# A change to a kernel

A Trainium2 kernel in raw Bass. Each change is traced through the code before it is run; then its result is given, and at the end why.

## The inputs

From the reference program:

~~~python
D_MODEL = 1024
BATCH = 1
SEQ = 512
DEPTH = 2
DEC_BATCH = 8
DEC_SEQ = 16
PAST_LEN = 1024
CHUNK = 64
N_HEADS = 16
HEAD_DIM = D_MODEL // N_HEADS
SB_BLOCK = 128
POOL_WINDOWS = (2, 4, 8, 16)
N_POOL_GROUPS = len(POOL_WINDOWS)
POOL_GROUP = D_MODEL // N_POOL_GROUPS
POOL_MAX = max(POOL_WINDOWS)
D_FF = ((8 * D_MODEL // 3 + 255) // 256) * 256
PLE_DIM = 256
N_POOL = (DEPTH + 1) // 2
N_SB = DEPTH // 2
ALPHA = (2.0 * DEPTH) ** 0.25
BETA = (8.0 * DEPTH) ** -0.25
LN_EPS = 1e-5
SB_SCALE = 1.0 / math.sqrt(HEAD_DIM)
kernel_name = "streaming_pool_stickbreak_hybrid"
_drawn_inputs = setup_inputs
def setup_inputs(seed: int = 0) -> dict:
    key = jax.random.key(seed)
    ks = jax.random.split(key, 20)
    nrm = jax.random.normal
    f32 = jnp.float32
    return {
        "x_prompt": nrm(ks[0], (BATCH, SEQ, D_MODEL), f32),
        "x_sample": nrm(ks[1], (DEC_BATCH, DEC_SEQ, D_MODEL), f32),
        "cache_k": nrm(ks[2], (N_SB, DEC_BATCH, PAST_LEN, N_HEADS, HEAD_DIM), f32),
        "cache_v": nrm(ks[3], (N_SB, DEC_BATCH, PAST_LEN, N_HEADS, HEAD_DIM), f32),
        "state_pool": nrm(ks[4], (N_POOL, DEC_BATCH, POOL_MAX - 1, D_MODEL), f32),
        "p_prompt": nrm(ks[5], (DEPTH, BATCH, SEQ, PLE_DIM), f32),
        "p_sample": nrm(ks[6], (DEPTH, DEC_BATCH, DEC_SEQ, PLE_DIM), f32),
        "ln_g": 1.0 + 0.02 * nrm(ks[7], (DEPTH, 4, D_MODEL), f32),
        "ln_b": 0.02 * nrm(ks[8], (DEPTH, 4, D_MODEL), f32),
        "ffn_w1": nrm(ks[9], (DEPTH, 2, D_MODEL, D_FF), f32) * D_MODEL ** -0.5,
        "ffn_w3": nrm(ks[10], (DEPTH, 2, D_MODEL, D_FF), f32) * D_MODEL ** -0.5,
        "ffn_w2": nrm(ks[11], (DEPTH, 2, D_FF, D_MODEL), f32) * (D_FF ** -0.5 * BETA),
        "pool_w": nrm(ks[12], (N_POOL, N_POOL_GROUPS, POOL_GROUP, POOL_GROUP), f32) * (POOL_GROUP ** -0.5 * BETA),
        "pool_scale": 1.0 + 0.02 * nrm(ks[13], (N_POOL, D_MODEL), f32),
        "sb_w_in": nrm(ks[14], (N_SB, D_MODEL, 3 * D_MODEL), f32) * D_MODEL ** -0.5,
        "sb_w_out": nrm(ks[15], (N_SB, D_MODEL, D_MODEL), f32) * (D_MODEL ** -0.5 * BETA),
        "ple_w_gate": nrm(ks[16], (DEPTH, D_MODEL, D_MODEL), f32) * D_MODEL ** -0.5,
        "ple_b_gate": 0.02 * nrm(ks[17], (DEPTH, D_MODEL), f32),
        "ple_w_proj": nrm(ks[18], (DEPTH, PLE_DIM, D_MODEL), f32) * (PLE_DIM ** -0.5 * BETA),
    }
def setup_inputs(seed=0):
    import zlib
    import numpy as np
    out = dict(_drawn_inputs(seed))
    spreads = {}
    factors = {'pool_scale': 23.673, 'ple_b_gate': 27.28}
    for name, (base, spread) in spreads.items():
        noise = np.random.default_rng([zlib.crc32(name.encode()), seed]).standard_normal(out[name].shape)
        drawn = base * np.exp(spread * noise) if base else spread * noise
        out[name] = __import__('jax').numpy.asarray(drawn.astype(out[name].dtype))
    for name, factor in factors.items():
        out[name] = (out[name] * factor).astype(out[name].dtype)
    return out
~~~

## The kernel

This version passes the check below. Parts that the changes do not touch are left out, as marked.

~~~python
from collections import namedtuple
from contextlib import ExitStack
import concourse.bass as bass
from concourse import mybir
P = 128
D_MODEL = 1024
SEQ = 512
DEPTH = 2
DEC_BATCH = 8
DEC_SEQ = 16
PAST = 1024
HEADS = 16
# ... lines 13 to 21 left out
TOKENS = SEQ + DEC_BATCH * DEC_SEQ
TILES = TOKENS // P
PROMPT_TILES = SEQ // P
DC = D_MODEL // P
# ... lines 26 to 33 left out
HT = TOKENS // 2
HC = DC // 2
HK = HC * P
QT = P // 2
ORDER = (4, 0, 1, 2, 3)
# ... lines 39 to 44 left out
ROUNDS = ((0, 2), (2, 4), (6, 4), (10, 4), (14, 4), (18, 4))
# ... lines 46 to 86 left out
def number_events():
# ... lines 88 to 91 left out
    count = {True: 0, False: 0}
    table = {}
    for k, key in enumerate(order):
        count[event_on_act(key[1])] += 1
# ... lines 96 to 101 stand in the diff
    def __init__(self, kind, layer, n=0, ln=None, then="none", halves=True):
        self.kind, self.layer, self.n = kind, layer, n
        self.ln, self.then, self.halves = ln, then, halves
        self.y0 = self.gate0 = self.norm0 = self.free0 = self.u0 = self.q0 = self.f = 0
        self.piece = {}
        self.item = {}
        self.prev = self.next = None
# ... lines 109 to 111 left out
Item = namedtuple("Item", "kind stage at slot col cols load")
def plan_stages():
    stages = [Stage("load", 0, then="blocks")]
# ... lines 115 to 130 left out
    def add_pieces(st, names):
        nonlocal pieces
        for name, bank in names:
            pieces += 1
            before = on_bank.get(bank, 0)
            on_bank[bank] = pieces
            st.piece[name] = (pieces, bank, before)
    for st, before in zip(stages, [None] + stages[:-1]):
        st.y0, st.gate0, st.norm0, st.free0 = y, gate, norm, free
        st.prev = before
        if before is not None:
            before.next = st
# ... lines 143 to 146 left out
        if st.kind in ("out", "embed"):
            y += 2 * TILES
            free += 6
        if st.kind == "embed":
            gate += 2 * TILES
            add_pieces(st, INPUT_PIECES)
        if st.kind == "pool":
            y += TILES
        if st.kind == "v":
            free += 6
# ... lines 157 to 163 stand in the diff
def count_lows(stages):
    count = {True: 0, False: 0}
    table = {}
    for st in stages:
        for name, (k, _, _) in st.piece.items():
# ... lines 169 to 172 left out
def plan_items(stages):
    items = []
    loads = []
    def add(st, kind, at, slot, load=None, col=0, cols=D_MODEL):
        st.item[kind, at] = len(items)
        items.append(Item(kind, st, at, SLOT[slot], col, cols, load))
    for st in stages:
        st.u0 = len(items)
        if st.kind == "ffn":
# ... lines 182 to 185 left out
            def first_diffs(q):
                add(st, "B", q, "cacc"[q] if q < 4 else "dc"[q % 2])
# ... lines 188 to 234 left out
def streaming_trunk(nc, x_prompt, x_sample, cache_k, cache_v, state_pool, p_prompt, p_sample, ln_g, ln_b, ffn_w1,
# ... lines 236 to 248 left out
    with ExitStack() as ctx:
        def sb(name, shape, dt=F32):
            return ctx.enter_context(nc.sbuf_tensor(name, shape, dt))
        def sem(name):
            return ctx.enter_context(nc.semaphore(name))
# ... lines 254 to 256 left out
        neg_ident = sb("neg_ident", [P, P], F32R)
# ... lines 258 to 282 left out
        xt_hi = place("xt", "xt_hi", [P, DC, TOKENS], F32R)
        xt_lo = place("xt", "xt_lo", [P, DC, TOKENS], F32R)
# ... lines 285 to 293 left out
        sums = place("work", "sums", [P, 3, HK], start=tmp_at + 3 * 4 * HT)
        sums3 = place("work", "sums3", [P, HK], start=t_at - 4 * HK)
        sums_right = place("work", "sums_right", [P, 4, HK], start=h_at + 8 * D_MODEL)
# ... lines 297 to 337 left out
        ps = ctx.enter_context(nc.psum_tensor("ps", [P, 8, 512], F32))
        const_step = sem("const_step")
        const_r = sem("const_r")
        x_loaded = [sem(f"x_loaded{t}") for t in range(TILES)]
# ... lines 342 to 368 left out
        quarter_copied = sem("quarter_copied")
        quarter_sums = sem("quarter_sums")
        quarter_hi = sem("quarter_hi")
        quarter_lo = sem("quarter_lo")
        o4_hi_done = sem("o4_hi_done")
# ... lines 374 to 379 stand in the diff
        eg_full = sem("eg_full")
        e_bias = sem("e_bias")
        e_sig = sem("e_sig")
# ... lines 383 to 387 left out
        x_norm = sem("x_norm")
        piece_full = sem("piece_full")
        piece_hi = sem("piece_hi")
        piece_lo = sem("piece_lo")
# ... lines 392 to 435 left out
        def load_source(key):
# ... lines 437 to 440 left out
            if kind == "down":
                r, k = at
                first, n = ROUNDS[r]
# ... lines 444 to 467 left out
        for n, (kind, st, at) in enumerate(loads):
# ... lines 469 to 493 left out
        for st in stages:
# ... lines 495 to 522 left out
        for u, item in enumerate(items):
            waits = []
            for col in range(item.col, item.col + item.cols, HK):
                before = holders.get((item.slot, col))
                if before is not None and freed[before] not in waits:
# ... lines 528 to 551 left out
        def token_operand(hl, c, t, blocks=True):
# ... lines 553 to 557 left out
        def hidden_operand(hl, c, t, blocks=True):
# ... lines 559 to 569 left out
        def pair_columns(b):
            return slice(QT + P * b, QT + P * (b + 1))
        low_at = count_lows(stages)
        def lowered(k):
            by_act, n = low_at[k]
# ... lines 575 to 580 stand in the diff
            return sums[:, k, :].rearrange("p (c n) -> p c n", n=P)[:, :, half * QT:(half + 1) * QT]
        def quarter_sum(k):
            return (sums[:, 2, :] if k < 2 else sums3[:, :])[:, (k % 2) * HC * QT:(k % 2 + 1) * HC * QT].rearrange(
                "p (c n) -> p c n", n=QT)
# ... lines 585 to 588 left out
        def quarter_operand(k, hl):
            if k == 0:
                return xt[hl][:, 0:HC, HT:HT + QT]
# ... lines 592 to 632 left out
        def attend(pe, split_of, feature_major, out_early):
            def mm(out, w, xx, start=False):
                return pe.matmul(out, w, xx, start=start, stop=True, skip_group_check=True)
# ... lines 636 to 676 left out
            def scores(i, u):
# ... lines 678 to 681 left out
                if UNITS[u][0] == "p":
# ... lines 683 to 686 left out
                    blocks = {0: [(4, 0), (3, P), (2, 2 * P)], 1: [(1, 0)], 2: [(0, 0)]}[part]
# ... lines 688 to 837 left out
        block = ctx.enter_context(nc.Block())
        @block.sync
        def _(sp):
# ... lines 841 to 851 left out
            def load_tile(t):
                sp.dma_start(x[:, t, :], xp[:, t, :] if t < PROMPT_TILES else xs).then_inc(x_loaded[t], 16)
# ... lines 854 to 865 left out
            def load_keys(sample):
                i, su = divmod(sample, 4)
                slot = sample % 2
                batch, blocks = sample_slices(su)
                for j in range(SB):
                    if sample >= 2:
                        sp.wait_ge(aux_full, event_at[(sample - 2) // 4, ("kT", (sample - 2) % 4, j)][0] + 1)
                    sp.dma_start(k_raw[:, slot, j], kc[:, batch + j, blocks, i * P:(i + 1) * P]).then_inc(k_loaded[slot], 16)
            def load_values(sample):
                i, su = divmod(sample, 4)
                slot = sample % 2
                batch, blocks = sample_slices(su)
                if sample >= 2:
                    sp.wait_ge(pv_done, NU * ((sample - 2) // 4) + SAMPLE_AT[(sample - 2) % 4] + 1)
                for j in range(SB):
                    sp.dma_start(v_raw[:, slot, j], vc[:, batch + j, blocks, i * P:(i + 1) * P]).then_inc(v_loaded[slot], 16)
# ... lines 882 to 905 left out
            for j, t in enumerate(ORDER):
                dst = y_prompt[0, t * P:(t + 1) * P, :] if t < PROMPT_TILES else y_sample.rearrange("b s d -> (b s) d")
                if j < TILES - 1:
                    sp.wait_ge(x_norm, last.norm0 + j + 1)
# ... lines 910 to 917 left out
        def _(pool):
# ... lines 919 to 932 left out
            def diffs(st, q):
                n = st.q0 + q
                pool.wait_ge(t13_done, n + 1)
                pool.tensor_tensor(t_buf[:, 1, :], raw_of(("up", st, q))[:, HK:], t_buf[:, 0, :],
                                   ALU.subtract).then_inc(t24_done, 1)
                pool.wait_ge(t24_done, 2 * n + 1)
                pool.tensor_tensor(t_buf[:, 3, :], raw_of(("gate", st, q))[:, HK:], t_buf[:, 1, :],
                                   ALU.subtract).then_inc(t24_done, 1)
            def quarter_of(st):
                f = st.next.f
                pool.wait_ge(quarter_copied, f + 1)
# ... lines 944 to 949 left out
                for k in range(3):
                    if st.kind == "load" and k == 1:
                        diffs(st.next, 0)
                    pool.wait_ge(quarter_hi, 3 * f + k + 1)
# ... lines 954 to 966 stand in the diff
                pool.tensor_tensor(sums_block(3), x[:, 0, 0:HK], x[:, 2, 0:HK], ALU.subtract).then_inc(sums_a, 1)
                pool.wait_ge(sums_a, 4 * f + 2)
                pool.tensor_tensor(sums_block(2), x[:, 0, HK:], sums_block(1), ALU.subtract).then_inc(sums_a, 1)
            def build_bands(st):
# ... lines 971 to 979 left out
                blocks = band.rearrange("p k t n -> p (k t) n")
# ... lines 981 to 983 left out
                pool.wait_ge(w_split, st.item["D", FC - 1] + 1)
# ... lines 985 to 1012 left out
            norms = [st for st in stages if st.ln is not None]
# ... lines 1014 to 1024 left out
                                    pattern=[[0, 3], [1, P]], channel_multiplier=-1))
            own = mask_f[:, 0, :].rearrange("p (b s) -> p b s", s=DEC_SEQ)
            link(pool.affine_select(out=own, in_=own, compare_op=ALU.is_ge, fill=MASKED, base=0,
                                    pattern=[[-DEC_SEQ, DEC_BATCH], [0, DEC_SEQ]], channel_multiplier=1))
# ... lines 1029 to 1035 stand in the diff
                        pool.wait_ge(x_norm, st.norm0)
                    load_gb(st)
                    for q in range(2, FC):
                        diffs(st, q)
                    if st.then == "window":
                        build_bands(st)
                    if st.next.kind == "embed":
                        pool.wait_ge(w_split, st.item["D", FC - 1] + 1)
                        load_p(st.layer)
                if st.kind == "pool":
                    window = st.prev
                    pool.wait_ge(x_norm, window.norm0 + ORDER.index(PROMPT_TILES) + 1)
# ... lines 1048 to 1052 left out
                    pool.wait_ge(x_norm, window.norm0 + ORDER.index(PROMPT_TILES - 1) + 1)
# ... lines 1054 to 1057 left out
                if st.kind == "embed":
# ... lines 1059 to 1061 left out
                    pool.wait_ge(x_norm, st.norm0)
# ... lines 1063 to 1118 left out
        @block.scalar
        def _(se):
            done = [0]
            def cvt_to(limit):
                while done[0] < min(limit, n_items):
                    u = done[0]
                    kind, st, at, slot, col, cols, key = items[u]
                    if u in pool_units:
                        se.wait_ge(w_scaled, pool_units.index(u) + 1)
                    elif kind in ("B", "D"):
                        se.wait_ge(t24_done, 2 * (st.q0 + at) + (1 if kind == "B" else 2))
                    else:
                        se.wait_ge(*loaded(key))
                    for free in slot_free[u]:
                        se.wait_ge(*free)
                    se.activation(ring[:, slot, 0, col:col + cols], conversion_source(u), ACT.Copy).then_inc(w_hi_done, 1)
                    done[0] += 1
            def deviation(st, j):
# ... lines 1137 to 1150 stand in the diff
                    return
                k, bank, _ = st.piece[f"x{j}"]
                by_act, n = low_at[k]
                if by_act:
                    se.wait_ge(piece_sub, n)
                    se.activation(piece_operand(st, ORDER[j], 1), piece_source(st, bank, ORDER[j]),
                                  ACT.Copy).then_inc(piece_lo_act, 1)
            def quarter_rounded(st):
                f = st.next.f
                se.wait_ge(*lowered(st.piece["x0"][0]))
                for k in range(3):
                    se.wait_ge(quarter_sums, 4 * f + (1, 3, 4)[k])
                    se.activation(quarter_operand(k, 0), quarter_parts(k), ACT.Copy).then_inc(quarter_hi, 1)
            def hi_sums12(st, b):
                k, bank, _ = st.piece["S12" + "ab"[b]]
                se.wait_ge(piece_full, k)
                cols = pair_columns(b)
                se.activation(xt_hi[:, 0:HC, HT + cols.start:HT + cols.stop],
                              ps[:, bank, :].rearrange("p (c t) -> p c t", t=P), ACT.Copy)
                se.activation(s_ops[:, 0, 0, :, cols], ps[:, bank + 1, :].rearrange("p (c t) -> p c t", t=P),
                              ACT.Copy).then_inc(piece_hi, 1)
            def hi_left43(st):
                k, bank, _ = st.piece["S43a"]
                se.wait_ge(piece_full, k)
                se.activation(s_ops[:, 1:3, 0, :, pair_columns(0)],
                              ps[:, bank:bank + 2, :].rearrange("p j (c t) -> p j c t", t=P),
                              ACT.Copy).then_inc(piece_hi, 1)
            def hi_right43(st, name):
                k, bank, _ = st.piece[name]
                n = ("S3b", "S4b").index(name)
                se.wait_ge(piece_full, k)
                se.activation(s_ops[:, 1 + n, 0, :, pair_columns(1)],
                              ps[:, bank + n, :].rearrange("p (c t) -> p c t", t=P), ACT.Copy).then_inc(piece_hi, 1)
            def hi_x22(st):
                k, bank, _ = st.piece["X22"]
                se.wait_ge(piece_full, k)
                se.activation(xt_hi[:, HC:DC, HT + QT:TOKENS].rearrange("p c (j t) -> p j c t", t=P),
                              ps[:, bank:bank + 2, :].rearrange("p j (c t) -> p j c t", t=P),
                              ACT.Copy).then_inc(piece_hi, 1)
            def p_hi_of(st, c):
                k, bank, _ = st.piece[f"p{c}"]
                se.wait_ge(piece_full, k)
                se.activation(p_hi[:, c, :], ps[:, bank:bank + 2, :].rearrange("p b n -> p (b n)")[:, 0:TOKENS],
                              ACT.Copy).then_inc(piece_hi, 1)
            def first_product(st, q):
                n = st.q0 + q
                se.wait_ge(p1_full, n + 1)
                se.wait_ge(g1_done, n)
                se.activation(c1, ps[:, up_bank(q), 0:HT], ACT.Copy).then_inc(c1_done, 1)
            def silu_of_first(st, q):
                n = st.q0 + q
                se.wait_ge(g1_done, n + 1)
                se.activation(gate_half(q, 0), gate_half(q, 0), ACT.Silu).then_inc(silu1_done, 1)
            def fifth_product(st, q):
# ... lines 1205 to 1207 left out
                se.activation(c5, ps[:, UP_BANK, 0:HT], ACT.Copy).then_inc(c5_done, 1)
            def common_sum(st, q):
# ... lines 1210 to 1212 left out
                se.activation(r_sum, ps[:, up_bank(q), 0:HT], ACT.Copy).then_inc(r_done, 1)
# ... lines 1214 to 1218 left out
            def hidden_hi(st, q):
# ... lines 1220 to 1223 left out
                r = max(r for r, (first, _) in enumerate(ROUNDS) if first <= q)
                if r:
                    se.wait_ge(acc_full, st.y0 + 2 * TILES * r)
                (prompt, sample), (of_prompt, of_sample) = hidden_parts(0, i), act_parts(q)
                se.activation(sample, of_sample, ACT.Copy)
                se.activation(prompt, of_prompt, ACT.Copy).then_inc(h_hi_done, 1)
# ... lines 1230 to 1249 stand in the diff
                fifth_product(st, 0)
                common_sum(st, 0)
                cvt_to(unit["D", 1] + 1)
# ... lines 1253 to 1255 left out
                cvt_to(unit["B", 2] + 1)
# ... lines 1257 to 1261 left out
                silu_of_first(st, 2)
# ... lines 1263 to 1289 left out
            def evacuate_event(key):
# ... lines 1291 to 1299 left out
                if name == "kT":
                    se.activation(kc_t[:, event[2]], src.rearrange("p (t n) -> p t n", n=P), ACT.Copy).then_inc(aux_free_act, 1)
                elif name == "kt4":
                    se.activation(k_tok[:, :, :], src.rearrange("p (t n) -> p t n", n=P),
                                  ACT.Copy).then_inc(aux_free_act, 1)
# ... lines 1305 to 1309 left out
            def attend_act():
# ... lines 1311 to 1317 left out
                def softplus_hi(i, u):
# ... lines 1319 to 1322 left out
                    se.activation(sp_hi[:, h, at:at + n], e_buf[:, g % 2, 0:n], ACT.Copy).then_inc(sp_hi_done, 1)
# ... lines 1324 to 1334 left out
                def split_o(c):
                    se.wait_ge(ot_act, c + 1)
                    se.activation(o_parts(0, c), o_source(c), ACT.Copy).then_inc(last_hi_done, 1)
                def turned(i, su, half):
                    evacuate_event((i, ("kT", su, 2 * half)))
                def save_prompt(i):
# ... lines 1341 to 1343 left out
                    se.activation(o_t[:, i, 0:PROMPT_TILES, :].rearrange("p t n -> p (t n)"), ps[:, 4, :],
                                  ACT.Copy).then_inc(ot_act, 1)
                def save_samples(i):
                    se.wait_ge(pv_done, NU * (i + 1))
                    se.activation(o_past[:, :, :], ps[:, 5, P:3 * P].rearrange("p (g n) -> p g n", g=2), ACT.Copy)
                    se.activation(o_t[:, i, PROMPT_TILES, :], ps[:, 5, 0:P], ACT.Copy).then_inc(past_saved, 1)
# ... lines 1350 to 1441 left out
            for st in stages:
                prev = st.prev
                if st.kind == "load":
                    se.preload_act_table(ACT.Silu)
                    hi(st, 0)
# ... lines 1447 to 1452 stand in the diff
                    block_products(st)
                    ahead = 2 if st.next.kind == "pool" else 4
                    first = st.next.u0
                    cvt_to(first + 1)
                    deviation(st, 0)
                    cvt_to(first + 2)
                    deviation(st, 1)
                    hi(st, 0)
                    cvt_to(first + min(ahead, 3))
                    low(st, 0)
# ... lines 1463 to 1465 left out
                    low(st, 1)
                    cvt_to(first + ahead)
                    hi(st, 2)
                    deviation(st, 4)
                if st.kind == "out":
# ... lines 1471 to 1473 left out
                    se.activation(xt4_hi[:, :, :], o_t[:, :, PROMPT_TILES, :], ACT.Copy).then_inc(o4_hi_done, 1)
# ... lines 1475 to 1545 left out
                if st.kind == "v":
                    low(prev, 2)
                    for n in range(2 * TILES):
                        dh, j = divmod(n, TILES)
                        se.wait_ge(v_full, n + 1)
                        se.activation(v_tok[:, 4 * dh:4 * dh + 4, ORDER[j], :],
                                      ps[:, n % 4, :].rearrange("p (c f) -> p c f", f=P), ACT.Copy).then_inc(v_done, 1)
# ... lines 1553 to 1566 left out
        def _(ve):
# ... lines 1568 to 1572 left out
            done = [0]
            def cvt_to(limit):
                while done[0] < min(limit, n_items):
                    u = done[0]
                    kind, st, at, slot, col, cols, key = items[u]
                    if u in pool_units:
                        ve.wait_ge(scale_loaded, 16)
                        ve.wait_ge(*loaded(key))
                        ve.tensor_tensor(raw_of(key), raw_of(key), scale_row, ALU.mult).then_inc(w_scaled, 1)
                    ve.wait_ge(w_hi_done, u + 1)
                    ve.tensor_tensor(ring[:, slot, 1, col:col + cols], conversion_source(u),
                                     ring[:, slot, 0, col:col + cols].bitcast(F32), ALU.subtract).then_inc(w_split, 1)
                    done[0] += 1
            def first_diffs(st, q):
                gate, up = ("gate", st, q), ("up", st, q)
                ve.wait_ge(*loaded(gate))
                ve.wait_ge(*loaded(up))
                a, b = raw_slot[load_at[gate]], raw_slot[load_at[up]]
                if st.q0 + q:
                    ve.wait_ge(w_split, (max(st.item["B", q - 1], st.item["D", q - 1]) if q else last_item_before(st, "D")) + 1)
                both = raw[:, a:b + 1:b - a, 0:HK] if b > a else raw[:, b:a + 1:a - b, 0:HK][:, ::-1, :]
                ve.tensor_tensor(t_buf[:, 0::2, :], raw_of(up).rearrange("p (k n) -> p k n", k=2), both,
                                 ALU.subtract).then_inc(t13_done, 1)
# ... lines 1596 to 1637 left out
            def centre(st, j):
# ... lines 1639 to 1641 left out
                ve.wait_ge(stat_done, st.norm0 + j + 1)
                ve.scalar_tensor_tensor(x[:, t, :], x[:, t, :], mv[:, t, 0:1], gains(st)[0][:, :],
                                        ALU.subtract, ALU.mult).then_inc(x_centred, 1)
            def rescale(st, j):
                t = ORDER[j]
                ve.wait_ge(std_done, st.norm0 + j + 1)
                link(ve.reciprocal(rstd[:, t:t + 1], std[:, t:t + 1]))
                ve.wait_ge(x_centred, st.norm0 + j + 1)
                ve.scalar_tensor_tensor(x[:, t, :], x[:, t, :], rstd[:, t:t + 1], gains(st)[1][:, :],
                                        ALU.mult, ALU.add).then_inc(x_norm, 1)
            def rescale_last(st, j):
                t = ORDER[j]
                ve.wait_ge(std_done, st.norm0 + j + 1)
                link(ve.reciprocal(rstd[:, t:t + 1], std[:, t:t + 1]))
                ve.wait_ge(x_centred, st.norm0 + j + 1)
# ... lines 1657 to 1666 left out
            def low(st, j):
                if st.then == "none":
                    return
                k, bank, _ = st.piece[f"x{j}"]
                t = ORDER[j]
                if low_at[k][0]:
                    return
                ve.wait_ge(piece_hi, k)
                ve.tensor_tensor(piece_operand(st, t, 1), piece_source(st, bank, t),
                                 piece_operand(st, t, 0).bitcast(F32), ALU.subtract).then_inc(piece_lo, 1)
            def low_sums12(st, b):
                k, bank, _ = st.piece["S12" + "ab"[b]]
                cols = pair_columns(b)
                right = slice(HT + cols.start, HT + cols.stop)
                ve.wait_ge(piece_hi, k)
                ve.tensor_tensor(xt_lo[:, 0:HC, right], ps[:, bank, :].rearrange("p (c t) -> p c t", t=P),
                                 xt_hi[:, 0:HC, right].bitcast(F32), ALU.subtract)
                ve.tensor_tensor(s_ops[:, 0, 1, :, cols], ps[:, bank + 1, :].rearrange("p (c t) -> p c t", t=P),
                                 s_ops[:, 0, 0, :, cols].bitcast(F32), ALU.subtract).then_inc(piece_lo, 1)
            def low_right43(st, name):
                k, bank, _ = st.piece[name]
                n = ("S3b", "S4b").index(name)
                cols = pair_columns(1)
# ... lines 1690 to 1692 left out
            def low_left43(st):
                k, bank, _ = st.piece["S43a"]
                cols = pair_columns(0)
                ve.wait_ge(piece_hi, k)
                ve.tensor_tensor(s_ops[:, 1:3, 1, :, cols], ps[:, bank:bank + 2, :].rearrange("p j (c t) -> p j c t", t=P),
                                 s_ops[:, 1:3, 0, :, cols].bitcast(F32), ALU.subtract).then_inc(piece_lo, 1)
            def low_x22(st):
                k, bank, _ = st.piece["X22"]
                lo, hi = (xx[:, HC:DC, HT + QT:TOKENS].rearrange("p c (j t) -> p j c t", t=P) for xx in (xt_lo, xt_hi))
# ... lines 1702 to 1719 stand in the diff
            def gate_of_first(st, q):
                n = st.q0 + q
                if n >= 2:
                    ve.wait_ge(h_lo_done, n - 1)
# ... lines 1724 to 1753 left out
                hi_prompt, hi_sample = hidden_parts(0, i)
                ve.tensor_tensor(sample, of_sample, hi_sample.bitcast(F32), ALU.subtract)
                ve.tensor_tensor(prompt, of_prompt, hi_prompt.bitcast(F32), ALU.subtract).then_inc(h_lo_done, 1)
            def block_products(st):
# ... lines 1758 to 1774 stand in the diff
                    pair_sums12(prev)
                    cvt_to(unit["C", 0] + 1)
                    gate_of_first(st, 0)
                    pair_sums43(prev)
                    cvt_to(unit["B", 0] + 1)
                    low_sums12(prev, 0)
                    gate_of_first(st, 1)
                    low_sums12(prev, 1)
                    low_left43(prev)
                    low_right43(prev, "S4b")
                    low_right43(prev, "S3b")
                    cvt_to(unit["D", 0] + 1)
                    first_diffs(st, 1)
                hidden_of_first(st, 0)
                cvt_to(unit["B", 1] + 1)
                up_of_second(st, 0)
                cvt_to(unit["D", 1] + 1)
# ... lines 1792 to 1877 left out
            def attend_dve():
# ... lines 1879 to 1923 left out
                def turned(i, su, half):
                    evacuate_event((i, ("kT", su, 2 * half + 1)))
# ... lines 1926 to 1985 left out
            ve.tensor_scalar(neg_ident[:], ident_f[:], -1.0, None, ALU.mult).then_inc(const_r, 1)
# ... lines 1987 to 1990 left out
            for st in stages:
                prev = st.prev
                if st.kind == "load":
# ... lines 1994 to 2001 stand in the diff
                    ahead = 2 if st.next.kind == "pool" else 4
                    first = st.next.u0
                    for j in range(TILES):
                        evacuate_down(st, LAST, 2 * j)
                        evacuate_down(st, LAST, 2 * j + 1)
                        if j < 3:
                            cvt_to(first + min(ahead, j + 1))
                        normalise(st, j)
                        if 1 <= j <= 3:
                            low(st, j - 1)
                        if j == 3:
                            cvt_to(first + ahead)
                if st.kind == "out":
                    unit = st.next.item
# ... lines 2016 to 2077 left out
                if st.kind == "pool":
                    unit = st.next.item
                    def mix(j):
# ... lines 2081 to 2085 left out
                        else:
                            ve.wait_ge(piece_full, prev.piece[f"x{j + 1}"][0])
# ... lines 2088 to 2126 left out
        def _(pe):
            def mm(out, w, xx, first, last):
                return pe.matmul(out, w, xx, start=first, stop=last, skip_group_check=True)
# ... lines 2130 to 2155 left out
            def piece_banks(st, name):
                k, bank, before = st.piece[name]
                if before:
                    pe.wait_ge(*lowered(before))
                return bank
            def turned(out, block, first):
                return pe.matmul(out, block, ident, start=first, stop=True, is_transpose=True, skip_group_check=True)
            def turn(st, j):
# ... lines 2164 to 2166 left out
                if st.kind == "load":
                    pe.wait_ge(x_loaded[t], 16)
                else:
                    pe.wait_ge(x_norm, st.norm0 + j + 1)
# ... lines 2171 to 2192 left out
                ins.then_inc(piece_full, 1)
            def subtract(st, j):
                if st.then == "none":
                    return
                k, bank, _ = st.piece[f"x{j}"]
                if not low_at[k][0]:
                    return
                t = ORDER[j]
                pe.wait_ge(piece_hi, k)
                for b in range(2):
                    rounded = piece_operand(st, t, 0)[:, 4 * b:4 * b + 4]
                    out = ps[:, bank + b, :].rearrange("p (c t) -> p c t", t=P)
                    if st.then == "blocks" and t == PROMPT_TILES:
                        out = out.rearrange("p c (b n) -> p c b n", b=2)
                    ins = mm(out, neg_ident[:], rounded, False, True)
                ins.then_inc(piece_sub, 1)
            def turn_block(st, name, first, second):
                bank = piece_banks(st, name)
                for n, block in enumerate((first, second)):
# ... lines 2212 to 2226 stand in the diff
                        ins = pe.transpose(ps[:, bank + n, c * P:(c + 1) * P], right_block(k)[:, c * P:(c + 1) * P], ident)
                    ins.then_inc(piece_full, 1)
            def turn_x22(st):
                if st.kind == "load":
                    for t in (2, 3):
                        pe.wait_ge(x_loaded[t], 16)
                else:
                    pe.wait_ge(x_norm, st.norm0 + TILES)
                bank = piece_banks(st, "X22")
                for b in range(2):
                    for c in range(HC):
                        ins = pe.transpose(ps[:, bank + b, c * P:(c + 1) * P], x[:, 2 + b, (HC + c) * P:(HC + c + 1) * P],
                                           ident)
                ins.then_inc(piece_full, 1)
            def block_product(bank, u, col, x_hi, x_lo, first):
                slot = items[u].slot
                for c in range(HC):
# ... lines 2244 to 2252 left out
            def product1(st, q):
                n, u = st.q0 + q, st.item["A", q]
                if q >= 3:
                    pe.wait_ge(silu2_done, n - 2)
                elif q == 0:
                    pe.wait_ge(*lowered(st.prev.piece["x2"][0]))
                    if st.prev.kind in ("pool", "out"):
                        pe.wait_ge(x_upd, st.y0 - 1)
                elif q == 1 and st.prev.kind == "pool":
                    pe.wait_ge(x_upd, st.y0)
                if q < 2 and st.prev.kind == "embed":
                    pe.wait_ge(e_bias, st.prev.gate0 + 2 * TILES - 1 + q)
                elif q == 2 and st.prev.kind == "embed":
                    pe.wait_ge(e_prod, st.prev.gate0 + 2 * TILES)
                split_of(u)
                block_product(up_bank(q), u, 0, *x11, True).then_inc(p1_full, 1)
            def product2(st, q):
                n, u = st.q0 + q, st.item["A", q]
                if q:
                    pe.wait_ge(g1_done, n)
                elif st.prev.kind == "out":
                    pe.wait_ge(x_upd, st.y0)
                elif st.prev.kind == "embed":
                    pe.wait_ge(e_prod, st.prev.gate0 + 2 * TILES - 1)
                block_product(GATE_BANK, u, HK, *x12, True).then_inc(p2_full, 1)
            def product3(st, q):
                n, u = st.q0 + q, st.item["C", q]
                if q == 0:
                    pe.wait_ge(*lowered(st.prev.piece["S4b"][0]))
# ... lines 2282 to 2284 left out
            def product4(st, q):
                n, u = st.q0 + q, st.item["D", q]
                if q == 0:
                    pe.wait_ge(*lowered(st.prev.piece["X22"][0]))
                pe.wait_ge(up2_done, n + 1)
                block_product(up_bank(q), u, HK, *x22, False).then_inc(p4_full, 1)
            def product5(st, q):
                n, u = st.q0 + q, st.item["B", q]
                if q == 0:
                    pe.wait_ge(*lowered(st.prev.piece["S12b"][0]))
                    pe.wait_ge(quarter_lo, 3 * st.f + 3)
                split_of(u)
                pe.wait_ge(up1_done, n)
                block_product(UP_BANK, u, 0, *s1_op, True).then_inc(p5_full, 1)
            def product6(st, q):
                n, u = st.q0 + q, st.item["B", q]
                pe.wait_ge(c1_done, n + 1)
                block_product(up_bank(q), u, HK, *s2_op, False).then_inc(p6_full, 1)
            def product7(st, q):
                n, u = st.q0 + q, st.item["D", q]
                split_of(u)
                if q == 0:
                    pe.wait_ge(*lowered(st.prev.piece["S3b"][0]))
# ... lines 2308 to 2317 left out
            def down_part(st, r, n, c):
                first, chunks = ROUNDS[r]
                dh, j = divmod(n, TILES)
                u = st.item["U", (r, (dh * chunks + c) // 2)]
                if c == 0:
# ... lines 2323 to 2325 left out
                    else:
                        pe.wait_ge(*lowered(st.prev.piece["X22"][0]))
                if n == 0:
                    pe.wait_ge(h_lo_done, st.q0 + first + c + 1)
# ... lines 2330 to 2354 left out
            def last_down(st):
# ... lines 2356 to 2367 left out
                for n in range(3, 2 * TILES):
                    pe.wait_ge(x_upd, st.y0 + 2 * TILES * LAST + n - 2)
                    for c in range(HCH):
                        if st.then == "window" and n in (6, 8) and c == 0:
                            turn(st, n // 2 - 3)
                        if st.then == "window" and n in (7, 9) and c == 0:
                            subtract(st, (n - 7) // 2)
                        if st.then != "window" and n >= 5 and n % 2 == 1 and c == 2:
                            turn(st, (n - 5) // 2)
                        if st.then != "window" and n >= 6 and n % 2 == 0 and c == 1:
# ... lines 2378 to 2381 left out
            for st in stages:
                prev = st.prev
                if st.kind == "load":
                    for t in range(3):
                        turn(st, t)
                if st.kind == "ffn":
                    if prev.kind == "pool":
                        turn(prev, 2)
# ... lines 2390 to 2414 stand in the diff
                    product5(st, 1)
                    product6(st, 1)
                    product4(st, 0)
                    product3(st, 1)
                    product7(st, 1)
                    product5(st, 2)
                    product6(st, 2)
# ... lines 2422 to 2457 left out
                if st.kind == "embed":
                    def gate(n):
# ... lines 2460 to 2466 left out
                        if dh == 0:
                            pe.wait_ge(*lowered(prev.piece[f"x{j}"][0]))
# ... lines 2469 to 2483 left out
                    def projection(n):
# ... lines 2485 to 2488 left out
                        elif n == 0:
                            pe.wait_ge(x_upd, st.y0)
                            pe.wait_ge(*lowered(st.piece["p1"][0]))
# ... lines 2492 to 2497 left out
                    def turn_inputs(c):
# ... lines 2499 to 2504 left out
                        ins.then_inc(piece_full, 1)
# ... lines 2506 to 2521 left out
                if st.kind == "pool":
                    def mix(j):
                        t = ORDER[j]
                        bank = 2 - 2 * (j % 2)
                        pe.wait_ge(*lowered(prev.piece[f"x{j}"][0]))
# ... lines 2527 to 2556 left out
                if st.kind == "v":
                    for n in range(2 * TILES):
# ... lines 2559 to 2565 left out
                        if dh == 0:
                            pe.wait_ge(*lowered(prev.piece[f"x{j}"][0]))
# ... lines 2568 to 2603 left out
~~~

## The check

Each version is built for the chip and then run in the instruction-level simulator with its race detector on. The run must end, and the outputs must be finite and agree with the reference within bounds. A version can fail by a data race, a semaphore race, a deadlock, NaN or inf, wrong values, a read of memory that it has not written, or a refusal by the build. The simulator fills memory that was never written with NaN and refuses most reads of bytes that still belong to an earlier tile.

## Change 1, to the kernel above

~~~diff
--- before.py
+++ after.py
@@ -96,6 +96,7 @@
         table[key] = (k, count[event_on_act(key[1])])
     return order, table
 BLOCK_PIECES = (("x0", 4), ("x1", 6), ("x2", 4), ("S12a", 6), ("S12b", 4), ("S43a", 6), ("S4b", 6), ("S3b", 6), ("X22", 6))
+LOAD_PIECES = (("x0", 4), ("x1", 6), ("x2", 2), ("S12a", 4), ("S43a", 6), ("S12b", 4), ("S4b", 6), ("S3b", 6), ("X22", 6))
 TILE_PIECES = (("x0", 4), ("x1", 6), ("x2", 4), ("x3", 6), ("x4", 4))
 INPUT_PIECES = (("p0", 6), ("p1", 4))
 class Stage:
@@ -157,7 +158,7 @@
         if st.ln is not None:
             norm += TILES
         if st.then == "blocks":
-            add_pieces(st, BLOCK_PIECES)
+            add_pieces(st, LOAD_PIECES if st.kind == "load" else BLOCK_PIECES)
         elif st.then != "none":
             add_pieces(st, TILE_PIECES)
     return stages
@@ -374,6 +375,8 @@
         o4_lo_done = sem("o4_lo_done")
         sums_a = sem("sums_a")
         sums_b = sem("sums_b")
+        diff_a = sem("diff_a")
+        diff_b = sem("diff_b")
         acc_full = sem("acc_full")
         x_upd = sem("x_upd")
         last_half = sem("last_half")
@@ -575,6 +578,8 @@
             return (piece_lo_act if by_act else piece_lo), n
         def right_block(k):
             return sums_right[:, k, :]
+        def pair_diff(b):
+            return sums_right[:, 2 * b:2 * b + 2, :].rearrange("p k n -> p (k n)")
         def sums_block(k):
             return sums[:, k, :] if k < 3 else sums3[:, :]
         def quarter(k, half):
@@ -954,13 +959,9 @@
                     pool.tensor_tensor(quarter_operand(k, 1), quarter_parts(k), quarter_operand(k, 0).bitcast(F32),
                                        ALU.subtract).then_inc(quarter_lo, 1)
             def pair_sums(st):
-                f = st.next.f
-                if st.kind == "load":
-                    pool.wait_ge(x_loaded[0], 16)
-                    pool.wait_ge(x_loaded[2], 16)
-                else:
-                    pool.wait_ge(x_norm, st.norm0 + ORDER.index(2) + 1)
-                pool.wait_ge(quarter_lo, 3 * f + 3)
+                f = st.next.f - 1
+                pool.wait_ge(x_norm, st.norm0 + ORDER.index(2) + 1)
+                pool.wait_ge(quarter_lo, 3 * f + 6)
                 pool.tensor_tensor(sums_block(0), x[:, 2, 0:HK], x[:, 2, HK:], ALU.add).then_inc(sums_a, 1)
                 pool.wait_ge(sums_a, 4 * f + 1)
                 pool.tensor_tensor(sums_block(1), sums_block(0), x[:, 0, 0:HK], ALU.subtract).then_inc(sums_a, 1)
@@ -1029,7 +1030,6 @@
             for st in stages:
                 if st.kind == "load":
                     quarter_of(st)
-                    pair_sums(st)
                 if st.kind == "ffn":
                     diffs(st, 1)
                     if st.f:
@@ -1137,14 +1137,17 @@
                 t = ORDER[j]
                 se.wait_ge(stat_done, st.norm0 + j + 1)
                 se.activation(std[:, t:t + 1], mv[:, t, 1:2], ACT.Sqrt, bias=eps).then_inc(std_done, 1)
+            def copy_quarters(st):
+                bank = st.piece["x0"][1]
+                se.activation(sums[:, 0:2, :], ps[:, bank:bank + 2, :], ACT.Copy).then_inc(quarter_copied, 1)
             def hi(st, j):
                 if st.then == "none":
                     return
                 k, bank, _ = st.piece[f"x{j}"]
                 t = ORDER[j]
                 se.wait_ge(piece_full, k)
-                if st.then == "blocks" and j == 0:
-                    se.activation(sums[:, 0:2, :], ps[:, bank:bank + 2, :], ACT.Copy).then_inc(quarter_copied, 1)
+                if st.then == "blocks" and j == 0 and st.kind != "load":
+                    copy_quarters(st)
                 se.activation(piece_operand(st, t, 0), piece_source(st, bank, t), ACT.Copy).then_inc(piece_hi, 1)
             def low(st, j):
                 if st.then == "none":
@@ -1230,20 +1233,26 @@
             def block_products(st):
                 prev = st.prev
                 unit = st.item
-                if prev.kind != "load":
+                if prev.kind == "load":
+                    first_product(st, 0)
+                    hi_sums12(prev, 0)
+                    cvt_to(unit["B", 0] + 1)
+                    hi_left43(prev)
+                    silu_of_first(st, 0)
+                    first_product(st, 1)
+                    cvt_to(unit["D", 0] + 1)
+                    hi_sums12(prev, 1)
+                else:
                     se.preload_act_table(ACT.Silu)
-                first_product(st, 0)
-                cvt_to(unit["B", 0] + 1)
-                first_product(st, 1)
-                silu_of_first(st, 0)
-                hi_sums12(prev, 0)
-                hi_sums12(prev, 1)
-                cvt_to(unit["A", 2] + 1)
-                hi_left43(prev)
+                    first_product(st, 0)
+                    cvt_to(unit["B", 0] + 1)
+                    first_product(st, 1)
+                    silu_of_first(st, 0)
+                    hi_sums12(prev, 0)
+                    hi_sums12(prev, 1)
+                    hi_left43(prev)
                 first_product(st, 2)
                 silu_of_first(st, 1)
-                if prev.kind == "load":
-                    cvt_to(unit["D", 0] + 1)
                 hi_right43(prev, "S4b")
                 hi_right43(prev, "S3b")
                 cvt_to(unit["D", 0] + 1)
@@ -1447,6 +1456,7 @@
                     hi(st, 1)
                     cvt_to(1)
                     hi(st, 2)
+                    copy_quarters(st)
                     quarter_rounded(st)
                     cvt_to(2)
                 if st.kind == "ffn":
@@ -1702,18 +1712,19 @@
                 ve.wait_ge(piece_hi, k)
                 ve.tensor_tensor(lo, ps[:, bank:bank + 2, :].rearrange("p j (c t) -> p j c t", t=P), hi.bitcast(F32),
                                  ALU.subtract).then_inc(piece_lo, 1)
+            def pair_diffs():
+                for t, done in ((0, diff_a), (1, diff_b)):
+                    ve.wait_ge(x_loaded[t], 16)
+                    ve.wait_ge(x_loaded[t + 2], 16)
+                    ve.tensor_tensor(pair_diff(t), x[:, t, :], x[:, t + 2, :], ALU.subtract).then_inc(done, 1)
             def pair_sums12(st):
-                f = st.next.f
-                if st.kind == "load":
-                    ve.wait_ge(x_loaded[1], 16)
-                    ve.wait_ge(x_loaded[3], 16)
-                else:
-                    ve.wait_ge(x_norm, st.norm0 + TILES)
+                f = st.next.f - 1
+                ve.wait_ge(x_norm, st.norm0 + TILES)
                 ve.tensor_tensor(sums_right[:, 0, :], x[:, 3, 0:HK], x[:, 3, HK:], ALU.add).then_inc(sums_b, 1)
                 ve.wait_ge(sums_b, 4 * f + 1)
                 ve.tensor_tensor(sums_right[:, 1, :], sums_right[:, 0, :], x[:, 1, 0:HK], ALU.subtract).then_inc(sums_b, 1)
             def pair_sums43(st):
-                f = st.next.f
+                f = st.next.f - 1
                 ve.tensor_tensor(sums_right[:, 3, :], x[:, 1, 0:HK], x[:, 3, 0:HK], ALU.subtract).then_inc(sums_b, 1)
                 ve.wait_ge(sums_b, 4 * f + 2)
                 ve.tensor_tensor(sums_right[:, 2, :], x[:, 1, HK:], sums_right[:, 1, :], ALU.subtract).then_inc(sums_b, 1)
@@ -1758,17 +1769,15 @@
                 prev = st.prev
                 unit = st.item
                 if prev.kind == "load":
-                    pair_sums12(prev)
-                    pair_sums43(prev)
+                    low_sums12(prev, 0)
                     gate_of_first(st, 0)
-                    low_sums12(prev, 0)
                     cvt_to(unit["B", 0] + 1)
+                    low_left43(prev)
+                    cvt_to(unit["A", 2] + 1)
                     gate_of_first(st, 1)
+                    first_diffs(st, 1)
+                    cvt_to(unit["D", 0] + 1)
                     low_sums12(prev, 1)
-                    cvt_to(unit["A", 2] + 1)
-                    low_left43(prev)
-                    cvt_to(unit["D", 0] + 1)
-                    first_diffs(st, 1)
                     low_right43(prev, "S4b")
                     low_right43(prev, "S3b")
                 else:
@@ -1994,8 +2003,9 @@
                     low(st, 0)
                     low(st, 1)
                     cvt_to(1)
+                    low(st, 2)
                     first_diffs(st.next, 0)
-                    low(st, 2)
+                    pair_diffs()
                     cvt_to(2)
                 if st.kind == "ffn":
                     block_products(st)
@@ -2212,15 +2222,40 @@
                     for c in range(HC):
                         ins = pe.transpose(ps[:, bank + n, c * P:(c + 1) * P], block[:, c * P:(c + 1) * P], ident)
                 ins.then_inc(piece_full, 1)
+            def turn_sum(bank, first, second):
+                for block in (first, second):
+                    for c in range(HC if block is not None else 0):
+                        ins = turned(ps[:, bank, c * P:(c + 1) * P], block[:, c * P:(c + 1) * P], block is first and c == 0)
+                return ins
+            def add_sums12(st, b):
+                pe.wait_ge(x_loaded[2 + b], 16)
+                pe.wait_ge(quarter_copied, 1)
+                bank = piece_banks(st, "S12" + "ab"[b])
+                turn_sum(bank, x[:, 2 + b, 0:HK], x[:, 2 + b, HK:])
+                turn_sum(bank + 1, x[:, 2 + b, 0:HK], x[:, 2 + b, HK:])
+                for xx in (xt_hi, xt_lo):
+                    ins = mm(ps[:, bank + 1, :].rearrange("p (c t) -> p c t", t=P), neg_ident[:],
+                             xx[:, 0:HC, pair_columns(b)], False, True)
+                ins.then_inc(piece_full, 1)
+            def add_left43(st):
+                pe.wait_ge(diff_a, 1)
+                bank = piece_banks(st, "S43a")
+                turn_sum(bank, pair_diff(0)[:, 0:HK], None)
+                turn_sum(bank + 1, pair_diff(0)[:, 0:HK], pair_diff(0)[:, HK:]).then_inc(piece_full, 1)
+            def add_right43(st):
+                pe.wait_ge(diff_b, 1)
+                bank = piece_banks(st, "S4b")
+                turn_sum(bank + 1, pair_diff(1)[:, 0:HK], pair_diff(1)[:, HK:]).then_inc(piece_full, 1)
+                turn_sum(bank, pair_diff(1)[:, 0:HK], None).then_inc(piece_full, 1)
             def turn_sums12(st, b):
-                f = st.next.f
+                f = st.next.f - 1
                 pe.wait_ge((sums_a, sums_b)[b], 4 * f + 2)
                 turn_block(st, "S12" + "ab"[b], *((right_block(k) if b else sums_block(k)) for k in (0, 1)))
             def turn_left43(st):
-                pe.wait_ge(sums_a, 4 * st.next.f + 4)
+                pe.wait_ge(sums_a, 4 * st.next.f)
                 turn_block(st, "S43a", sums_block(3), sums_block(2))
             def turn_right43(st):
-                pe.wait_ge(sums_b, 4 * st.next.f + 4)
+                pe.wait_ge(sums_b, 4 * st.next.f)
                 bank = piece_banks(st, "S4b")
                 for n, k in ((1, 2), (0, 3)):
                     for c in range(HC):
@@ -2390,25 +2425,29 @@
                         subtract(prev, 2)
                     product1(st, 0)
                     if prev.kind == "load":
+                        add_sums12(prev, 0)
                         product2(st, 0)
+                        add_left43(prev)
                         product1(st, 1)
+                        product2(st, 1)
+                        add_sums12(prev, 1)
+                        product1(st, 2)
+                        add_right43(prev)
+                        product2(st, 2)
+                        product5(st, 0)
+                        product6(st, 0)
                     else:
                         product1(st, 1)
                         product2(st, 0)
                         product1(st, 2)
-                    turn_sums12(prev, 0)
-                    product2(st, 1)
-                    turn_sums12(prev, 1)
-                    turn_left43(prev)
-                    if prev.kind == "load":
-                        product1(st, 2)
-                    else:
+                        turn_sums12(prev, 0)
+                        product2(st, 1)
+                        turn_sums12(prev, 1)
+                        turn_left43(prev)
                         product2(st, 2)
-                    product5(st, 0)
-                    turn_right43(prev)
-                    product6(st, 0)
-                    if prev.kind == "load":
-                        product2(st, 2)
+                        product5(st, 0)
+                        turn_right43(prev)
+                        product6(st, 0)
                     product3(st, 0)
                     product7(st, 0)
                     turn_x22(prev)
~~~

### Trace

1. The hunks in order.
- `LOAD_PIECES`: load stage only; x2 moves to bank 2, S12a to 4, S43a goes ahead of S12b, S12b stays on 4.
- New semaphores `diff_a`, `diff_b`; `pair_diff(b)` is a view of `sums_right` blocks 2b and 2b+1.
- Pool `pair_sums`: load branch dropped, `f` becomes `st.next.f - 1`, the quarter wait becomes `3 * f + 6`; its load call is removed.
- ACT: `copy_quarters` split out and, for load, run after `hi(st, 2)`; `block_products` reordered for load.
- DVE: `pair_diffs` added; `pair_sums12` loses the load branch; `block_products` reordered for load; `low(st, 2)` moved ahead of `first_diffs(st.next, 0)`.
- PE: `turn_sum`, `add_sums12`, `add_left43`, `add_right43` added; `turn_*` counts lowered by one stage; load order of the first FFN rewritten.

2. Piece numbering. The load stage gives x0=1, x1=2, x2=3, S12a=4, S43a=5, S12b=6, S4b=7, S3b=8, X22=9. PE issues add_sums12(0), add_left43, add_sums12(1), add_right43, turn_x22, so `piece_full` climbs 4, 5, 6, 7, 8, 9. ACT runs `hi_sums12(0)`, `hi_left43`, `hi_sums12(1)`, S4b, S3b. DVE runs `low_sums12(0)`, `low_left43`, `low_sums12(1)`, S4b, S3b. All three agree with the table.

3. Banks. Does x2 on 2 and 3 collide with FFN banks? `product1(st, 0)` waits `lowered(st.prev.piece["x2"][0])`; that low read follows `piece_hi`, so both readers of x2 are finished before any product writes. Does S12a overwrite banks 4 and 5 under the moved quarter copy? `add_sums12` has `pe.wait_ge(quarter_copied, 1)` and `piece_banks` waits for the low of x0. Both readers are covered.

4. `add_sums12` arithmetic. Bank+1 gets the transposes of both halves of tile 2+b, then minus the hi and lo of `xt[:, 0:HC, pair_columns(b)]`, columns 64 to 191 for b=0. With `start` true only on the first transpose, the Trainium skill's PSUM page has that write clear the bits of the whole bank; later columns find clear bits and overwrite, and the second round adds, fp32 transposes setting their bits there. x0 and x1 are lowered by the time x2 is, as the DVE issues and counts them in that order. S1 minus x0-left is the old `sums_block(1)`. The values agree.

5. `sums_right` writers for load: `pair_diffs` writes blocks 0 to 3 after waits on `x_loaded[t]` and `x_loaded[t + 2]`, with `diff_a` and `diff_b` waited on by PE. Block 0 holds x0-left minus x2-left, the old difference 3; adding the right half's difference gives x0-right − x2-right + x0-left − x2-left. The old chain gives block 2 = x0-right − (x2-left + x2-right − x0-left), the same. It closes.

6. Stage counters: `sums_a` receives no load increments, so the first non-load user has f = next.f − 1 and starts from 0 if the load's FFN has f = 0 (`add_sums12` and its single `quarter_copied` count suit that). `turn_left43` waits `4 * st.next.f`, equal to 4·(f−1)+4. Consistent.

7. The DVE order in `block_products` for load is now `low_sums12(prev, 0)`, `gate_of_first(st, 0)`, `cvt_to(unit["B", 0] + 1)`, `low_left43`, `cvt_to(unit["A", 2] + 1)`, `gate_of_first(st, 1)`, `first_diffs(st, 1)`, `cvt_to(unit["D", 0] + 1)`. Formerly `cvt_to(unit["D", 0] + 1)` stood before `first_diffs(st, 1)`. What does `first_diffs` wait for? Its lines are `if st.q0 + q:` then `ve.wait_ge(w_split, (max(st.item["B", q - 1], st.item["D", q - 1]) if q else ...) + 1)`. With q=1 that is `w_split >= max(B0, D0) + 1`. The increment of `w_split` is in this same engine's `cvt_to`, one per item, so item D0 gives the count D0+1.

8. Is D0 already converted when that wait is reached? That depends on the item order, whose lines in `plan_items` are left out. Both cases can be run.
- A2 before D0 in the list: `cvt_to(unit["A", 2] + 1)` stops with `done[0] = A2 + 1`, at most D0. `w_split` is then at most D0, while the wait needs at least D0+1. The only remaining increments lie behind the wait in the DVE's own queue. The DVE stalls for ever.
- D0 before A2: the DVE wait would be satisfied, provided `cvt_to(A2 + 1)` completes. That needs `w_hi_done >= A2 + 1` from ACT.

9. ACT in the second case. Its load order is `first_product(0)`, `hi_sums12(0)`, `cvt_to(unit["B", 0] + 1)`, `hi_left43`, `silu_of_first(0)`, `first_product(1)`, `cvt_to(unit["D", 0] + 1)`, `hi_sums12(1)`, `first_product(2)`. The old explicit `cvt_to(unit["A", 2] + 1)` is gone. If A2 followed D0, ACT would reach `first_product(2)`, which waits `p1_full >= 3`, without having converted A2. PE's `product1(st, 2)` calls `split_of(u)` on A2, so it waits for that conversion. That too is a cycle. If A2 preceded both B0 and D0 the first case of step 8 still applies, provided D0 is still unconverted.

10. Could earlier calls have converted D0? Before the block the DVE runs only `cvt_to(1)` and `cvt_to(2)`, items 0 and 1. `cvt_to(unit["B", 0] + 1)` reaches D0 only if D0 precedes B0; then D0 also precedes either A2, with ACT's limit B0+1, or A2 lies below B0. That last order makes the old `cvt_to(unit["A", 2] + 1)` and `cvt_to(unit["D", 0] + 1)` after B0 idle on both engines. Conversion of D0 also waits for the second Pool increment of `t24_done` while B0 waits for the first, which argues for B0 first. The old calls on both engines, B0, A2, D0, point to that order.

11. Consequences: with the DVE stopped in `first_diffs(st, 1)`, `low_sums12(prev, 1)` never runs. PE's `product5(st, 0)` waits `lowered` of S12b, Pool's `diffs(st, 1)` waits `t13_done` 2, and ACT stops soon after on later work. No other engine raises `w_split`.

12. The waits of steps 2 to 6 close, so no race or wrong value comes earlier. The certain fault is the self-wait of the DVE on `w_split`, met on every schedule in the first FFN. The forecast is a hang.

Verdict before the run: it deadlocks (chance of passing: 4 in 100).

### Result

The version failed with a data race.

~~~text
PsumBankConflict: PSUM bank conflict (core 0): Activation READ(ps) and the earlier DVE READ(ps) both use PSUM bank 4, partitions 0-31, and nothing orders them: the earlier instruction is DVE instruction #6 and engine Activation is only synchronized with DVE instructions through #2.
Prior Instruction I-6569 : DVE TensorTensor wait:S[piece_hi]>=1 out=[dt.float32r@xt_lo_50_set:[[5120, 128], [320, 16], [1, 64]]] in=[dt.float32@ps_set+2048:[[4096, 128], [1, 1024]], dt.float32@xt_hi_49_set:[[5120, 128], [320, 16], [1, 64]]] op=AluOpType.subtract  update:S[piece_lo]++1
Current Instruction I-2087 : ACT Activation out=[dt.float32@sums_60_set:[[1536, 128], [1, 1024]]] in=[dt.float32@ps_set+2048:[[4096, 128], [1, 1024]], 0, 1, 0] func=ActivationFunctionType.Copy  update:S[quarter_copied]++1
~~~

## Trying a fix

The message pairs a DVE subtract out of bank 4, `low(st, 0)`, which waits for `piece_hi` 1, with the later Activation copy into `sums`. Activation is synchronized with DVE only through #2; the subtract is #6. The old `hi(st, 0)` copied before incrementing `piece_hi`, so that wait ordered both reads. Placing `copy_quarters(st)` after `hi(st, 2)` removed the order, and the wait for x0's low comes only inside `quarter_rounded`. The copy needs that wait ahead of it; the load branch is the one place where it was moved. Separately, steps 7 and 8 found `first_diffs(st, 1)` waiting for D0's `w_split` before the DVE's own explicit conversion call. D0 likely follows B0 and A2, so the two calls are exchanged; if D0 is already converted, the exchange does nothing.

~~~diff
--- before.py
+++ after.py
@@ -1457,4 +1457,5 @@
                     cvt_to(1)
                     hi(st, 2)
+                    se.wait_ge(*lowered(st.piece["x0"][0]))
                     copy_quarters(st)
                     quarter_rounded(st)
@@ -1776,6 +1777,6 @@
                     cvt_to(unit["A", 2] + 1)
                     gate_of_first(st, 1)
+                    cvt_to(unit["D", 0] + 1)
                     first_diffs(st, 1)
-                    cvt_to(unit["D", 0] + 1)
                     low_sums12(prev, 1)
                     low_right43(prev, "S4b")
~~~

The subtract's `piece_lo` now precedes the copy, and it needs only `piece_hi` 1, already raised, so no cycle forms. ACT's D0 conversion needs only `g1_done` 1 and products that come before it, so the exchanged DVE call can finish. The remaining risk is memory overlap: PE reaches `product2(st, 1)` without the old wait chain through `quarter_lo`, and `pair_diffs` writes `sums_right` earlier. Most of the placements there are left out. Chance of passing: 62 in 100.

The patched version passed the check.

The run confirms that the patched version passes as a whole, on the simulator only, as it was not run on a chip. The wait on `lowered(st.piece["x0"][0])` orders the two reads and so cures the race; it gives up only an overlap of the copy with x0's low. The exchange in `block_products` was not tested alone, and the try's place for D0 in the item order is a guess at left-out lines. The try's list of what ACT's D0 conversion needs was too short: `cvt_to` also waits for `t24_done` and for any `slot_free` counts, and `hi_sums12` and `hi_left43` ahead of it wait for `piece_full` 4 and 5. The lines that fill `slot_free` are left out, so that no cycle forms there rests on the run.

## Why change 1 failed

The Trainium skill's PSUM page gives the rule: two engines on one bank and quadrant must be ordered, even for two reads. The same page calls ScalarE's queue strict FIFO, so before the change `piece_hi` 1 stood for both ACT reads.

The second fault, if D0 is still unconverted there, has its own rule: an engine must not wait for a count that only a later instruction of its own queue raises.

On a chip the same page measures ScalarE read against VectorE read as `PSUM_COLLISION` with mostly wrong data, so an overlap would do harm (not run).

The trace in hindsight. Step 3 went wrong. Of banks 4 and 5 it asked only whether `add_sums12` overwrites them, and it closed with "Both readers are covered." That settles PE's write against the two readers. It assumed without checking that the ACT and DVE reads need no order between them, though the printed `low` and the load branch showed that none was left.

Step 12's "no race or wrong value comes earlier" is therefore false: the conflict lies in the load stage, ahead of the first FFN. Its "certain fault" also claims too much, as step 10 only argued for an item order whose lines are left out.

The stall of steps 7 to 11 is a second fault, likely real, but no run showed it: the race ended the first run, and the item order is left out. The patched version does not have it, as its `cvt_to(unit["D", 0] + 1)` comes ahead of `first_diffs(st, 1)`.

To carry over. When a change moves a PSUM read past the increment that released another engine's read of the same bank and quadrant, check that a semaphore still orders the two reads. Covering the next write to the bank is not enough.
